# A change to a kernel

A Trainium2 kernel in raw Bass. Each change is traced through the code before it is run; then its result is given, and at the end why.

## The inputs

From the reference program:

~~~python
D_MODEL = 1024
BATCH = 1
SEQ = 2048
DEPTH = 1
DEC_BATCH = 8
DEC_SEQ = 4
PAST_LEN = 16384
PAGE_SIZE = 128
M_HEADS = 4
M_QK_DIM = 64
M_V_DIM = 128
M_WIDTH = M_HEADS * M_V_DIM
M_CHUNK = 128
FORGET_BIAS = 3.0
A_HEADS = 8
A_KV_HEADS = 2
A_GROUP = A_HEADS // A_KV_HEADS
A_HEAD_DIM = 64
A_WIDTH = A_HEADS * A_HEAD_DIM
WINDOW = 128
ROPE_THETA = 10000.0
D_FF = 2816
CONV_W = 3
EPS = 1e-6
SPLIT_SIZES = (M_HEADS * M_QK_DIM, M_HEADS * M_QK_DIM, M_WIDTH, M_WIDTH, M_HEADS, M_HEADS,
               A_WIDTH, A_KV_HEADS * A_HEAD_DIM, A_KV_HEADS * A_HEAD_DIM, 2 * D_MODEL)
D_IN_PROJ = sum(SPLIT_SIZES)
kernel_name = "hybrid_mlstm_swa_convffn_step"
F32 = jnp.float32
_drawn_inputs = setup_inputs
def setup_inputs(seed: int = 0) -> dict:
    key = jax.random.key(seed)
    ks = jax.random.split(key, 24)
    nrm = jax.random.normal
    D = D_MODEL
    return {
        "x_prompt": nrm(ks[0], (BATCH, SEQ, D), F32),
        "x_sample": nrm(ks[1], (DEC_BATCH, DEC_SEQ, D), F32),
        "state_mlstm_C": 0.5 * nrm(ks[2], (DEPTH, DEC_BATCH, M_HEADS, M_QK_DIM, M_V_DIM), F32),
        "state_mlstm_n": 0.5 * nrm(ks[3], (DEPTH, DEC_BATCH, M_HEADS, M_QK_DIM), F32),
        "state_mlstm_m": nrm(ks[4], (DEPTH, DEC_BATCH, M_HEADS), F32),
        "cache_swa_k": nrm(ks[5], (DEPTH, DEC_BATCH, WINDOW, A_KV_HEADS, A_HEAD_DIM), F32),
        "cache_swa_v": nrm(ks[6], (DEPTH, DEC_BATCH, WINDOW, A_KV_HEADS, A_HEAD_DIM), F32),
        "state_ffn_conv": nrm(ks[7], (DEPTH, DEC_BATCH, CONV_W - 1, 2 * D_FF), F32),
        "g_mix": 1.0 + 0.05 * nrm(ks[8], (DEPTH, D), F32),
        "w_in": nrm(ks[9], (DEPTH, D, D_IN_PROJ), F32) * D ** -0.5,
        "b_igate": 0.1 * nrm(ks[10], (DEPTH, M_HEADS), F32),
        "b_fgate": FORGET_BIAS + 0.5 * nrm(ks[11], (DEPTH, M_HEADS), F32),
        "g_mhead": 1.0 + 0.05 * nrm(ks[12], (DEPTH, M_HEADS, M_V_DIM), F32),
        "a_sinks": 0.5 * nrm(ks[13], (DEPTH, A_KV_HEADS, A_GROUP), F32),
        "w_a": nrm(ks[14], (DEPTH, M_WIDTH, D), F32) * M_WIDTH ** -0.5,
        "w_b": nrm(ks[15], (DEPTH, A_WIDTH, D), F32) * A_WIDTH ** -0.5,
        "w_out": nrm(ks[16], (DEPTH, D, D), F32) * D ** -0.5,
        "g_ffn": 1.0 + 0.05 * nrm(ks[17], (DEPTH, D), F32),
        "w_up": nrm(ks[18], (DEPTH, D, 2 * D_FF), F32) * D ** -0.5,
        "w_conv": nrm(ks[19], (DEPTH, CONV_W, 2 * D_FF), F32) * CONV_W ** -0.5,
        "b_conv": 0.02 * nrm(ks[20], (DEPTH, 2 * D_FF), F32),
        "w_down": nrm(ks[21], (DEPTH, D_FF, D), F32) * D_FF ** -0.5,
        "g_final": 1.0 + 0.05 * nrm(ks[22], (D,), F32),
    }
def setup_inputs(seed=0):
    import zlib
    import numpy as np
    out = dict(_drawn_inputs(seed))
    spreads = {}
    factors = {'g_mhead': 3.567, 'a_sinks': 122.508, 'b_conv': 3.761}
    for name, (base, spread) in spreads.items():
        noise = np.random.default_rng([zlib.crc32(name.encode()), seed]).standard_normal(out[name].shape)
        drawn = base * np.exp(spread * noise) if base else spread * noise
        out[name] = __import__('jax').numpy.asarray(drawn.astype(out[name].dtype))
    for name, factor in factors.items():
        out[name] = (out[name] * factor).astype(out[name].dtype)
    return out
~~~

## The kernel

This version passes the check below. Parts that the changes do not touch are left out, as marked.

~~~python
import math
from contextlib import ExitStack
import concourse.bass as bass
from concourse import mybir
F32 = mybir.dt.float32
F32R = mybir.dt.float32r
ALU = mybir.AluOpType
ACT = mybir.ActivationFunctionType
AX = mybir.AxisListType
P = 128
D = 1024
KT = D // P
# ... lines 13 to 21 left out
FF = 2816
FT = FF // P
# ... lines 24 to 67 left out
def project_phase(nc, a, scratch, ctx, ev, sb, pb, next_ev):
# ... lines 69 to 74 left out
    low, high = scratch["low"], scratch["high"]
# ... lines 76 to 79 left out
    raw = [k8(low[:, 2112 * i:2112 * i + 2112]) for i in range(WRAWS)]
# ... lines 81 to 92 left out
    xs, blank = sb("a_xs", [P, KT, SAMP]), low[:, 6400:6625]
    sout = [low[:, 6400:6528], low[:, 6528:6656], high[:, 9232:9360], sb("a_sout", [P, 66])[:]]
# ... lines 95 to 112 left out
    def _(sp):
# ... lines 114 to 146 left out
        def ahead():
# ... lines 148 to 150 left out
            sp.dma_start(low[:, 0:KT * TB].rearrange("p (k t) -> p k t", k=KT), xns[:, :, 0:TB]).then_inc(next_ev("gx_in"), 16)
            for u in range(GRAWS):
                at = KT * TB + KT * P * u
                sp.dma_start(k8(low[:, at:at + KT * P]), a["w_mix"][:, :, C_MO + P * u:C_MO + P * u + P]
# ... lines 155 to 375 left out
MO = 4
# ... lines 377 to 394 left out
def mixer_phase(nc, a, scratch, ctx, ev, sb, pb, next_ev):
# ... lines 396 to 402 left out
    low, high = scratch["low"], scratch["high"]
# ... lines 404 to 411 left out
    K = lambda name, r=P: cst[0:r, CAT[name][0]:CAT[name][1]]
# ... lines 413 to 467 left out
    raw = [low[:, KT * TB + KT * P * i:KT * TB + KT * P * i + KT * P] for i in range(GRAWS)]
    wh = [sb(f"gwh{i}", [P, KT * P], F32R) for i in range(GWS)]
    wl = [sb(f"gwl{i}", [P, KT * P], F32R) for i in range(GWS)]
    xs = low[:, 0:KT * TB]
# ... lines 472 to 1532 left out
LAST = FT - GT * GROUPS
SPANS = 5
TB = (SEQ + SAMP) // SPANS
MO = 4
SGN = MO + 2 * KT
RAWS = 3
PAIRS = 3
START = (0, 696, 1392, SEQ + SAMP)
WIDE = 348
END = PAIRS - 1
WIDTH = [(START[p + 1] - START[p]) // 2 for p in range(PAIRS)]
# ... lines 1544 to 1547 left out
TILE = list(range(GT * GROUPS, FT)) + list(range(GT * GROUPS))
# ... lines 1549 to 1572 left out
def plan():
# ... lines 1574 to 1576 left out
    for p in range(PAIRS):
        at = 0
        for part in range(len(PARTS)):
            stop = FT if part + 2 >= len(PARTS) else BEGIN[part + 1] + 1
            for r in range(at, stop):
                units += [("q", FT * p + r, j) for j in range(NQ)]
# ... lines 1583 to 1593 left out
QC = [[FIRST[AT["q", n, j]] for j in range(NQ)] for n in range(FT * PAIRS)]
# ... lines 1595 to 1597 left out
def banks():
    bank, before, count, at = [], [], [0] * 8, 0
    for v, (kind, b, i) in enumerate(PLAN):
# ... lines 1601 to 1605 left out
        elif kind == "down":
# ... lines 1607 to 1609 left out
        before.append([count[m] for m in mine])
# ... lines 1611 to 1619 left out
def pair_at(v):
    kind, n, _ = PLAN[v]
    return n if kind == "down" else n // FT
# ... lines 1623 to 1630 left out
def chunk_of_pair(e):
    v, _ = CHUNK[e]
    kind, n, i = PLAN[v]
    return FIRST[AT["down", 0, i]] if kind == "down" else QC[n % FT][i]
# ... lines 1635 to 1640 left out
def posts():
    out = {}
    for n in range(FT * PAIRS):
        v = behind(n)
        steps = (("c12", "taps1"), ("taps0",), (), (), ("product",), ("high",), ("low",))
        if PLAN[v][0] == "down":
            steps = (("c12", "taps1"), ("taps0", "product"), ("high", "low"))
# ... lines 1648 to 1665 left out
def ffn_phase(nc, a, scratch, ctx, ev, sb, pb, next_ev):
# ... lines 1667 to 1672 left out
    low, high = scratch["low"], scratch["high"]
    eps, spare = sb("f_eps", [P, 1]), sb("f_spare", [P, 1])
    gffn, gfin = sb("f_gffn", [P, KT]), sb("f_gfin", [P, KT])
    cst = sb("f_cst", [P, BLOCKS, FT, 16])
    oc = sb("f_oc", [P, BLOCKS, FT, 20])
# ... lines 1678 to 1681 left out
    with ExitStack() as early:
        es = lambda n, s, d=F32: early.enter_context(nc.sbuf_tensor(n, s, d))
        es("f_gap", [P, 2 * XT - KT * TB * 3 - 2 * TB * (KT - 1)])
        xspan = [k8(low[:, 0:KT * TB]), es("f_xspan", [P, KT, TB])]
# ... lines 1686 to 1697 left out
    xres = low[:, 0:KT * W2].rearrange("p (k t) -> p k t", k=KT)
    at = KT * W2
    ones, taps = low[:, at:at + P], low[:, at + P:at + P + 8 * FT].rearrange("p (f c) -> p f c", f=FT)
# ... lines 1701 to 1727 left out
    def shifted(p, flat, t, j):
        w = WEND if p == END else 2 * WIDTH[p]
# ... lines 1730 to 1735 left out
    def pieces(p, t, h):
        w = WIDTH[p]
# ... lines 1738 to 1741 left out
    pair_of = lambda n: n // FT
    sum_done = lambda n, w: 4 * n + SUM_ORDER.index(w) + 1
    tile_of = lambda n: TILE[n % FT]
# ... lines 1745 to 1748 left out
    def chunk_ready(engine, e):
# ... lines 1750 to 1753 left out
        elif kind == "down":
# ... lines 1755 to 1794 left out
    for _p in range(1, PAIRS):
# ... lines 1796 to 1800 left out
    for _n in range(FT):
# ... lines 1802 to 1811 left out
    for _p in range(1, PAIRS):
        _n = FT * _p
# ... lines 1814 to 1817 left out
    fin_sum = {AT["q", FT * p + 1, 6]: p - 1 for p in range(1, PAIRS)}
    fin_root = {AT["q", FT * p + 2, 0]: p - 1 for p in range(1, PAIRS)}
    fin_invert = {AT["q", FT * p + 2, 1]: p - 1 for p in range(1, PAIRS)}
# ... lines 1821 to 1823 left out
    xres_at = {AT["q", FT * p + 3 + j, 2]: (p, j) for p in range(1, PAIRS) for j in range(2)}
    xres_at.update({AT["q", 3, j]: (0, j) for j in range(2)})
    issue = {}
    for e in range(len(CHUNK)):
# ... lines 1828 to 1836 left out
        early = 8 if kind == "down" else 9 if n <= FT else 11
# ... lines 1838 to 1840 left out
        elif n >= FT:
# ... lines 1842 to 1850 left out
    def _(sp):
# ... lines 1852 to 1864 left out
        def load_role(n, name):
# ... lines 1866 to 1870 left out
            elif name in ("a11", "a12", "s3"):
                wait(sp, "h_lo", KT * SPANS)
            elif n == 1:
# ... lines 1874 to 1876 left out
            if 0 < n <= FT:
# ... lines 1878 to 1921 left out
        def stage_in(p, k):
# ... lines 1923 to 1926 left out
            elif k == 0:
                sp.wait_ge(ev("xn_out"), 128 if p == 1 else 160)
                sp.wait_ge(ev("conv0"), FT * p)
                sp.wait_ge(ev("conv1"), FT * p)
                sp.wait_ge(ev("tail_ready"), 2 * FT * p)
            elif k == 1 and p > 1:
                sp.wait_ge(ev("y_ready"), KT * (p - 1))
            wait(sp, "x_lo", 3 * (n - 1))
            w2 = 2 * WIDTH[p]
            dst = stage[n % 2].rearrange("p (h t) -> p h t", h=2)[:, :, 0:w2]
# ... lines 1937 to 1942 left out
        def xres_in(p, j):
# ... lines 1944 to 1948 left out
            w2 = 2 * WIDTH[p]
            sp.dma_start(xres[:, MO * j:MO * j + MO, 0:w2], xrs[:, MO * j:MO * j + MO, START[p]:START[p + 1]]).then_inc(ev(f"xres_in{j}"), 16)
        for o in range(1, 4):
            gates_in(0, o)
        for v, (kind, b, i) in enumerate(PLAN):
            for item in issue.get(v, ()):
                if item[0] == "unit":
                    load_unit(item[1])
                elif item[0] == "down":
                    load_down(item[1])
                elif item[0] == "parts":
# ... lines 1960 to 2003 left out
        sp.wait_ge(ev("tail_ready"), 2 * FT * PAIRS)
# ... lines 2005 to 2017 left out
    def _(pe):
        def product(out, e0, K, xhi, xlo, start=True, stop=True, low=None, at=0, last=0):
# ... lines 2020 to 2025 left out
            for lo, hi in ((0, K - last), (K - last, K)):
                for k in range(lo, hi):
                    if k % 4 == 0:
                        ready(e0 + k // 4, "w_hi", "hi_in")
                    if low:
                        wait(pe, low, at + k + 1)
# ... lines 2032 to 2043 left out
        def final_sum(p):
            w = WIDTH[p]
# ... lines 2046 to 2051 left out
        for v, (kind, b, i) in enumerate(PLAN):
            if kind in ("branch", "down"):
                if kind == "branch" and i == 0 and b > 0:
                    wait(pe, "h_lo", KT * (b + 1))
                for s in range(2):
# ... lines 2057 to 2063 left out
                    if kind == "branch":
                        product(ps[n][:, 0:TB], FIRST[v] + s, MO, lambda k: hh[:, MO * s + k, :], lambda k: hl[:, MO * s + k, :],
                                low="h_lo" if v == 0 else None, at=MO * s)
                    else:
                        part, w = i // KT, WIDTH[b]
                        g0 = FT * b + BEGIN[part]
# ... lines 2070 to 2072 left out
                        product(ps[n][:, 0:w], FIRST[v], PARTS[part], lambda k: cut(0, k), lambda k: cut(1, k),
                                start=not seeded(v))
            elif kind == "out":
# ... lines 2076 to 2079 left out
                product(ps[n][:, 0:TB], FIRST[v], KT, lambda k: mh[:, k, :], lambda k: ml[:, k, :],
                        low="mixed_lo" if i == 0 else None, at=KT * b, last=2 if i == 0 else 0,
                        start=not seeded(v))
            else:
                n, p = b, pair_of(b)
                w, (name, x, bank) = WIDTH[p], PRODUCTS[i]
                if n % FT == 0 and i == 0:
# ... lines 2087 to 2091 left out
                elif i == 1:
                    wait(pe, "q7_ready", n)
                elif i == 2:
                    wait(pe, "b_seeded", n + 1)
                elif i == 4:
                    wait(pe, "d_seeded", n + 1)
                elif i == 5:
                    wait(pe, "e_seeded", n + 1)
                elif i == 6:
                    wait(pe, "c22_ready", n + 1)
                j = XT_AT[x]
                product(ps[bank][:, 0:w], FIRST[v], 4, lambda k: xth[:, j, k, 0:w], lambda k: xtl[:, j, k, 0:w],
# ... lines 2104 to 2112 left out
    def _(act):
# ... lines 2114 to 2149 left out
        def prep_high(p, k):
            n, w = 4 * p + k, WIDTH[p]
# ... lines 2152 to 2157 left out
            elif k == 0:
                act.wait_ge(ev("mm_done"), group_done(FT * p - 1, NQ - 1))
            act.activation(xth[:, 0, k, 0:w], st[:, 0, 0:w], ACT.Copy).then_inc(ev("x_hi"), 1)
            act.activation(xth[:, 1:3, k, 0:w], st[:, 1, 0:2 * w].rearrange("p (j t) -> p j t", j=2), ACT.Copy).then_inc(ev("x_hi"), 1)
        def prep_sums_high(p, k):
            n, w = 4 * p + k, WIDTH[p]
            act.wait_ge(ev("t_ready"), n + 1)
            act.activation(xth[:, 3:7, k, 0:w], tsum[:, :, 0:w], ACT.Copy).then_inc(ev("x_hi"), 1)
        def first_seed(n):
            w = WIDTH[pair_of(n)]
# ... lines 2168 to 2172 left out
        def seventh(n):
            w = WIDTH[pair_of(n)]
# ... lines 2175 to 2177 left out
        def next_seeds(n):
            w = WIDTH[pair_of(n)]
# ... lines 2180 to 2187 left out
        def c11(n):
            w = WIDTH[pair_of(n)]
# ... lines 2190 to 2200 left out
        def kept_in(v, s):
            kind, p, i = PLAN[v]
            return xspan[p % 2][:, i, :] if kind == "out" else xres[:, i % KT, WIDTH[p] * s:WIDTH[p] * s + WIDTH[p]]
# ... lines 2204 to 2219 left out
        def scaled(n, s):
# ... lines 2221 to 2224 left out
            wait(act, "hid_ready" if s else "g_lo", n)
# ... lines 2226 to 2228 left out
        def gelu(n):
            w2 = 2 * WIDTH[pair_of(n)]
            act.wait_ge(ev("conv0"), n + 1)
            act.activation(c[0][:, 0:w2], c[0][:, 0:w2], ACT.Gelu).then_inc(ev("gelu_ready"), 1)
        def g_high(n):
            p = pair_of(n)
            w2 = 2 * WIDTH[p]
            act.wait_ge(ev("hid_ready"), n + 1)
            if n >= SLOTS_G:
                old = n - SLOTS_G
                act.wait_ge(ev("mm_done"), last_down(pair_of(old), part_of(old % FT)))
            act.activation(gh[n % SLOTS_G][0][:, 0:w2], c[0][:, 0:w2], ACT.Copy).then_inc(ev("g_hi"), 1)
        def final_square(p, x):
            k, s = x // 2, x % 2
            w = WIDTH[p]
# ... lines 2244 to 2248 left out
        def final_root(p):
            w = WIDTH[p]
# ... lines 2251 to 2253 left out
        def weighted(k):
            act.wait_ge(ev("fsq_ready"), 2 * KT * END + 2 * k + 2)
            t = xres[:, k, 0:2 * WIDTH[END]]
# ... lines 2257 to 2266 left out
        for v, (kind, b, i) in enumerate(PLAN):
            if kind == "q":
                if i == 1:
                    first_seed(b)
                elif i == 2:
                    seventh(b)
                elif i == 3:
                    next_seeds(b)
                elif i == 4:
# ... lines 2276 to 2282 left out
            for name, n in post.get(v, ()):
# ... lines 2284 to 2287 left out
                if name == "product":
# ... lines 2289 to 2336 left out
    def _(dve):
# ... lines 2338 to 2343 left out
        def weight_sum(n, w):
# ... lines 2345 to 2350 left out
            elif w == 2:
# ... lines 2352 to 2354 left out
            elif w == 3:
# ... lines 2356 to 2387 left out
        def prep_sums(p, k):
            n, w = 4 * p + k, WIDTH[p]
# ... lines 2390 to 2393 left out
            if k == 0 and p > 0:
                dve.wait_ge(ev("g_lo"), FT * p)
# ... lines 2396 to 2402 left out
        def prep_lows(p, k):
            n, w = 4 * p + k, WIDTH[p]
            st = stage[n % 2].rearrange("p (h t) -> p h t", h=2)
            dve.wait_ge(ev("x_hi"), 3 * n + 1)
            dve.tensor_tensor(xtl[:, 0, k, 0:w], st[:, 0, 0:w], xth[:, 0, k, 0:w].bitcast(F32), ALU.subtract).then_inc(ev("x_lo"), 1)
            dve.wait_ge(ev("x_hi"), 3 * n + 2)
            dve.tensor_tensor(xtl[:, 1:3, k, 0:w], st[:, 1, 0:2 * w].rearrange("p (j t) -> p j t", j=2), xth[:, 1:3, k, 0:w].bitcast(F32),
                              ALU.subtract).then_inc(ev("x_lo"), 1)
            dve.wait_ge(ev("x_hi"), 3 * n + 3)
            dve.tensor_tensor(xtl[:, 3:7, k, 0:w], tsum[:, :, 0:w], xth[:, 3:7, k, 0:w].bitcast(F32), ALU.subtract).then_inc(ev("x_lo"), 1)
        def c22(n):
            dve.wait_ge(ev("mm_done"), group_done(n, 4))
            dve.wait_ge(ev("q7_ready"), n + 1)
            wait(dve, "conv1", n)
            wait(dve, "tail_ready", 2 * n)
            for t, f in pieces(pair_of(n), u[1], 1):
                ins = dve.tensor_tensor(t, f(value), f(ps[3]), ALU.subtract)
            ins.then_inc(ev("c22_ready"), 1)
        def c21(n):
            dve.wait_ge(ev("mm_done"), group_done(n, 5))
            for t, f in pieces(pair_of(n), u[1], 0):
                ins = dve.tensor_tensor(t, f(ps[4]), f(value), ALU.add)
            ins.then_inc(ev("c21_ready"), 1)
        def taps_of(n, s):
            p, f = pair_of(n), tile_of(n)
            tap = lambda j: taps[:, f, 4 * s + j:4 * s + j + 1]
            dve.wait_ge(ev(f"scaled{s}"), n + 1)
            dve.wait_ge(ev(f"head{s}"), n + 1)
            for o, t in shifted(p, c[s], u[s], 1):
                ins = dve.scalar_tensor_tensor(o, t, tap(1), o, ALU.mult, ALU.add)
            ins.then_inc(ev(f"tap{s}"), 1)
            dve.wait_ge(ev(f"tap{s}"), n + 1)
            for o, t in shifted(p, c[s], u[s], 0):
                ins = dve.scalar_tensor_tensor(o, t, tap(0), o, ALU.mult, ALU.add)
            ins.then_inc(ev(f"conv{s}"), 1)
        def product(n):
            w2 = 2 * WIDTH[pair_of(n)]
            dve.wait_ge(ev("gelu_ready"), n + 1)
            dve.wait_ge(ev("conv1"), n + 1)
            dve.tensor_tensor(c[0][:, 0:w2], c[0][:, 0:w2], c[1][:, 0:w2], ALU.mult).then_inc(ev("hid_ready"), 1)
        def g_low(n):
            w2 = 2 * WIDTH[pair_of(n)]
            dve.wait_ge(ev("g_hi"), n + 1)
            hi, lo = gh[n % SLOTS_G]
            dve.tensor_tensor(lo[:, 0:w2], c[0][:, 0:w2], hi[:, 0:w2].bitcast(F32), ALU.subtract).then_inc(ev("g_lo"), 1)
        def final_invert(p):
            w = WIDTH[p]
            dve.wait_ge(ev("frt_ready"), 2 * p + 2)
            t = facc.rearrange("p (s t) -> p s t", s=2)[:, :, 0:w]
            dve.reciprocal(t, t).then_inc(ev("finv_ready"), 1)
            dve.wait_ge(ev("finv_ready"), p + 1)
        def y_normed(p, k):
            w = WIDTH[p]
            two = lambda t: t.rearrange("p (s t) -> p s t", s=2)
            t = two(xres[:, k, 0:2 * w])
            dve.scalar_tensor_tensor(t, t, gfin[:, k:k + 1], two(facc)[:, :, 0:w], ALU.mult, ALU.mult).then_inc(ev("y_ready"), 1)
        h_low(0, 0)
        w_low(0)
        w_low(1)
        for k in range(1, KT):
            h_low(0, k)
        dve.memset(ones, 1.0)
        dve.memset(eps[:], EPS)
        dve.memset(oc[:], 0.0).then_inc(ev("fones_ready"), 1)
        for e in range(2, FIRST[2]):
            w_low(e)
        split = FIRST[2]
        residuals = 0
        for v, (kind, b, i) in enumerate(PLAN):
            if kind == "q":
                if i == 5:
                    c22(b)
                elif i == 6:
                    c21(b)
            names = post.get(v, ())
            for n, w in sums_at.get(v, ()):
                weight_sum(n, w)
            for e in range(split, split_until(v)):
                w_low(e)
            split = max(split, split_until(v))
            for name, n in names:
                if name == "taps1":
# ... lines 2485 to 2491 stand in the diff
            if kind == "branch":
                wait(dve, "sg_ready", KT * b + i + 1)
                dve.wait_ge(ev("mm_done"), DONE[v] - 1)
                dve.tensor_tensor(gate_tile(i, 0), gate_tile(i, 0), ps[BANK[v][0]][:, 0:TB], ALU.mult).then_inc(ev(f"ps_read{BANK[v][0]}"), 1)
                if i:
                    mixed_low(b, i - 1)
                dve.wait_ge(ev("mm_done"), DONE[v])
                dve.tensor_tensor(gate_tile(i, 1), gate_tile(i, 1), ps[BANK[v][1]][:, 0:TB], ALU.mult).then_inc(ev(f"ps_read{BANK[v][1]}"), 1)
                if b > 0 and 2 <= i < 6:
                    if i == 2:
                        invert(b - 1)
                    for k in (2 * i - 4, 2 * i - 3):
                        x_normed(b - 1, k)
            elif kind == "out":
                if i == 0:
                    mixed_low(b, KT - 1)
                    residuals += len(span_halves(b))
                    dve.wait_ge(ev("xr_in"), 16 * residuals)
                if not seeded(v):
                    dve.wait_ge(ev("mm_done"), DONE[v])
                    t = xspan[b % 2][:, i, :]
                    dve.tensor_tensor(t, ps[BANK[v][0]][:, 0:TB], t, ALU.add).then_inc(ev(f"ps_read{BANK[v][0]}"), 1)
                if b + 1 < SPANS and 3 <= i < 7:
                    for k in (2 * i - 6, 2 * i - 5):
                        if k < MO:
                            h_gate(b + 1, k)
                        h_low(b + 1, (k + MO) % KT)
            elif kind == "down":
                part, o = i // KT, i % KT
                w = WIDTH[b]
                if part == 0 and o % MO == 0:
                    dve.wait_ge(ev(f"xres_in{o // MO}"), 16 * (b + 1))
                for s in range(0 if seeded(v) else 2):
                    dve.wait_ge(ev("mm_done"), DONE[v] - 1 + s)
                    t = xres[:, o, w * s:w * s + w]
                    dve.tensor_tensor(t, ps[BANK[v][s]][:, 0:w], t, ALU.add).then_inc(ev(f"ps_read{BANK[v][s]}"), 1)
            if v in span4_at:
                if v == min(span4_at):
                    invert(SPANS - 1)
                for k in span4_at[v]:
                    x_normed(SPANS - 1, k)
            if v in prep_low:
                prep_lows(*prep_low[v])
            if v in prep_at:
                prep_sums(*prep_at[v])
            if v in fin_invert:
                final_invert(fin_invert[v])
            if v in fin_y:
                y_normed(*fin_y[v])
        final_invert(END)
        w = WIDTH[END]
        two = lambda t: t.rearrange("p (s t) -> p s t", s=2)
        for k in range(KT):
            dve.wait_ge(ev("y_weighted"), k + 1)
            t = two(xres[:, k, 0:2 * w])
            dve.tensor_tensor(t, t, two(facc)[:, :, 0:w], ALU.mult).then_inc(ev("y_ready"), 1)
    @block.gpsimd
    def _(pool):
        def copy(dst, src):
            unit = ones[:, 0:1] if len(src.shape) == 2 else (ones[:, 0:1, None] if len(src.shape) == 3 else ones[:, 0:1, None, None])
            return pool.tensor_tensor(dst, src, unit.to_broadcast(list(src.shape)), ALU.mult)
        def mix(b, o):
            for i in range(2):
                evacuated(pool, AT["branch", b, o], i)
            pool.tensor_tensor(gate_tile(o, 0), gate_tile(o, 0), gate_tile(o, 1), ALU.add).then_inc(ev("mixed"), 1)
        def total(b, o):
            wait(pool, "sq_ready", KT * b + o + 1)
            if o:
                wait(pool, "acc_ready", KT * b + o)
                pool.tensor_tensor(acc, acc, sq[o % 2], ALU.add).then_inc(ev("acc_ready"), 1)
            else:
                wait(pool, "st_done", b)
                copy(acc, sq[0]).then_inc(ev("acc_ready"), 1)
        def head(n, s):
            p, f = pair_of(n), tile_of(n)
            wait(pool, f"conv{s}", n)
            if n % FT == 0:
                wait(pool, "x_lo", 12 * (p + 1))
            ins = copy(u[s][:, 0:2], oc[:, 1, f, 2 * s:2 * s + 2])
            if p == END:
                ins = copy(by_half(u[s], 0), cst[:, :, f, 8 * s:8 * s + 8].rearrange("p h (s j) -> p h s j", s=BS))
            ins.then_inc(ev(f"head{s}"), 1)
        def tail(n, s):
            p, f = pair_of(n), tile_of(n)
            pool.wait_ge(ev("c22_ready" if s else "c12_ready"), n + 1)
            pool.wait_ge(ev(f"head{s}"), n + 1)
            w = WEND if p == END else 2 * WIDTH[p]
            ins = copy(oc[:, 1, f, 2 * s:2 * s + 2], u[s][:, w:w + 2])
# ... lines 2580 to 2585 stand in the diff
            wait(pool, "fsq_ready", 2 * KT * p + x + 1)
            t = facc[:, WIDE * s:WIDE * s + w]
            if k:
                wait(pool, "facc_ready", 2 * KT * p + x - 1)
                pool.tensor_tensor(t, t, fsq[x % 2][:, 0:w], ALU.add).then_inc(ev("facc_ready"), 1)
            else:
                wait(pool, "y_ready", KT * p)
                copy(t, fsq[x % 2][:, 0:w]).then_inc(ev("facc_ready"), 1)
        pool.wait_ge(ev("fones_ready"), 1)
        for v, (kind, b, i) in enumerate(PLAN):
            if kind == "branch":
                mix(b, i)
            elif kind == "out":
                total(b, i)
            if v == AT["q", 0, 0]:
                for s in (1, 0):
                    head(0, s)
            for name, n in post.get(v, ()):
                if name == "c12":
                    for s in (1, 0):
                        tail(n, s)
# ... lines 2607 to 2612 stand in the diff
                for x in (2 * (i % KT), 2 * (i % KT) + 1):
                    final_total(END, x)
def build(nc, a):
    scratch = {
        "normed": nc.dram_tensor("xn_rows", [P, KT, (CHUNKS + 1) * P], F32).ap(),
        "rows": nc.dram_tensor("proj_rows", [CHUNKS + 1, P, WROW], F32).ap(),
        "mixed": nc.dram_tensor("mixer_rows", [P, KT, SEQ + SAMP], F32).ap(),
        "maxima": nc.dram_tensor("chunk_maxima", [CHUNKS, MH * P], F32).ap(),
        "gates": nc.dram_tensor("gate_rows", [SPANS, SGN, P, TB], F32).ap(),
        "x_res": nc.dram_tensor("x_rows", [P, KT, SEQ + SAMP], F32).ap(),
        "x_norm": nc.dram_tensor("xn_ffn_rows", [P, KT, SEQ + SAMP], F32).ap(),
        "up_parts": nc.dram_tensor("up_parts", [FT, 4, 2, P, QUAD], F32).ap(),
        "down_parts": nc.dram_tensor("down_parts", [len(PARTS) * KT, 2, P, QUAD], F32).ap(),
    }
    def events_of(tag):
        events = {}
        def ev(name):
            if name not in events:
                events[name] = nc.alloc_semaphore(tag + name)
            return events[name]
        return ev, events
    (ev_a, all_a), (ev_m, all_m), (ev_f, _) = (events_of(t) for t in ("a_", "m_", "f_"))
    def phase(program, ev, next_ev):
        with ExitStack() as ctx:
            program(nc, a, scratch, ctx, ev, lambda n, s, d=F32: ctx.enter_context(nc.sbuf_tensor(n, s, d)),
                    lambda n, s: ctx.enter_context(nc.psum_tensor(n, s, F32)), next_ev)
    with ExitStack() as outer:
        for name, width in (("low", 2 * KT * TB), ("high", HIGH), ("ghd", MO)):
            scratch[name] = outer.enter_context(nc.sbuf_tensor("both_" + name, [P, width], F32))
        phase(project_phase, ev_a, ev_m)
        nc.clear_and_free_semaphores(list(all_a.values()))
        nc.all_engine_barrier()
        phase(mixer_phase, ev_m, ev_f)
        nc.clear_and_free_semaphores(list(all_m.values()))
        nc.all_engine_barrier()
        phase(ffn_phase, ev_f, None)
def kernel(**inputs):
    import numpy as np
    import concourse.bacc as _bacc
    from concourse.bass_utils import run_bass_kernel_spmd as _run
    g = {k: np.asarray(v) for k, v in inputs.items()}
    f = np.float32
    x = np.zeros((CHUNKS + 3, P, KT, P), f)
    x[:CHUNKS] = g["x_prompt"][0].reshape(CHUNKS, P, KT, P).transpose(0, 3, 2, 1)
    xs = g["x_sample"].reshape(SAMP, D)
    x[CHUNKS, :, :, :SAMP] = xs.reshape(SAMP, KT, P).transpose(2, 1, 0)
    xb = np.concatenate([g["x_prompt"][0].reshape(BLOCKS, PT, D), xs.reshape(BLOCKS, BS * STEPS, D)], 1)
    xb = xb.transpose(0, 2, 1).reshape(BLOCKS, KT, P, T)
    w = g["w_in"][0].reshape(KT, P, -1).transpose(1, 0, 2)
    wmix = np.concatenate([w[..., 0:1536], w[..., 1544:2312], w[..., 1536:1544]], -1)
    def tiled(w, k):
        w = w.reshape(k, P, -1, P).transpose(2, 1, 0, 3)
        return w.reshape(w.shape[0], P, k * P)
    gate = tiled(g["w_in"][0][:, 2312:], KT).reshape(2, KT, P, KT * P).transpose(1, 0, 2, 3)
    br = np.stack([tiled(g["w_a"][0], 4), tiled(g["w_b"][0], 4)], 1)
    up = tiled(g["w_up"][0], KT).reshape(2, FT, P, KT * P).transpose(1, 0, 2, 3)
    dn = g["w_down"][0]
    w_dn = np.stack([tiled(dn[i * GT * P:(i + 1) * GT * P], GT) for i in range(GROUPS)])
    w_dl = tiled(dn[GROUPS * GT * P:], LAST)
    taps = np.concatenate([g["w_conv"][0], g["b_conv"]], 0).reshape(4, 2, FT, P).transpose(2, 3, 1, 0).reshape(FT, P, 8)
    state = g["state_ffn_conv"][0].reshape(BLOCKS, BS, 2, 2, FT, P).transpose(0, 4, 5, 3, 1, 2).reshape(BLOCKS, FT, P, 16)
    pos = np.zeros((CHUNKS + 2, P), np.int32)
    pos[:CHUNKS] = np.arange(SEQ).reshape(CHUNKS, P)
    pos[CHUNKS, :SAMP] = 16384 + np.arange(SAMP) % STEPS
    inv = np.power(f(10000.0), -(np.arange(0, HD, 2).astype(f) / f(HD)), dtype=f)
    ang = (pos.astype(f)[..., None] * inv).astype(f).astype(np.float64)
    cos, sin = np.cos(ang).astype(f), np.sin(ang).astype(f)
    rope = np.stack([np.concatenate([cos, cos], -1), np.concatenate([-sin, sin], -1)], 2)
    ins = {
        "x": x, "xb": xb, "consts": _C, "rope": rope, "w_mix": wmix, "w_gate": gate, "w_br": br,
        "w_out": tiled(g["w_out"][0], KT), "w_up": up, "w_dn": w_dn, "w_dl": w_dl, "taps": taps, "conv_state": state,
        "g_mix": g["g_mix"][0].reshape(KT, P).T, "g_ffn": g["g_ffn"][0].reshape(KT, P).T,
        "g_final": g["g_final"].reshape(KT, P).T,
        "b_igate": g["b_igate"][0], "b_fgate": g["b_fgate"][0], "a_sinks": g["a_sinks"].reshape(-1),
        "g_mhead": g["g_mhead"].reshape(-1),
        "cache_k": g["cache_swa_k"][0].reshape(SEQS, WIN, P).transpose(1, 0, 2),
        "cache_v": g["cache_swa_v"][0].reshape(SEQS, WIN, P).transpose(1, 0, 2),
        "state_cn": np.concatenate([g["state_mlstm_C"][0], g["state_mlstm_n"][0][..., None]], -1).transpose(1, 2, 0, 3),
        "state_m": np.repeat(g["state_mlstm_m"][0], STEPS, 0),
    }
    outs = {"o_pk": (P, P), "o_pv": (P, P), "o_pcn": (MH, DK, DA), "o_pm": (1, MH),
            "o_sk": (SEQS, WIN, P), "o_sv": (SEQS, WIN, P), "o_scn": (MH, DK, SEQS, DA),
            "o_sm": (SEQS, MH), "o_conv": (BLOCKS + 1, FT, P, 20), "o_y": (BLOCKS, KT, P, T)}
# ... lines 2696 to 2716 left out
~~~

## The check

Each version is built for the chip and then run in the instruction-level simulator with its race detector on. The run must end, and the outputs must be finite and agree with the reference within bounds. A version can fail by a data race, a semaphore race, a deadlock, NaN or inf, wrong values, a read of memory that it has not written, or a refusal by the build. The simulator fills memory that was never written with NaN and refuses most reads of bytes that still belong to an earlier tile.

## Change 1, to the kernel above

~~~diff
--- before.py
+++ after.py
@@ -2485,7 +2485,7 @@
                     taps_of(n, 1)
                 elif name == "taps0":
                     taps_of(n, 0)
-                elif name == "product":
+                elif name == "product" and n >= FT:
                     product(n)
                 elif name == "low":
                     g_low(n)
@@ -2580,6 +2580,11 @@
             if p == END:
                 ins = copy(oc[:, :, f, 4 + 8 * s:12 + 8 * s].rearrange("p h (s j) -> p h s j", s=BS), by_half(u[s], STEPS))
             ins.then_inc(ev("tail_ready"), 1)
+        def first_product(n):
+            w2 = 2 * WIDTH[0]
+            pool.wait_ge(ev("gelu_ready"), n + 1)
+            pool.wait_ge(ev("conv1"), n + 1)
+            pool.tensor_tensor(c[0][:, 0:w2], c[0][:, 0:w2], c[1][:, 0:w2], ALU.mult).then_inc(ev("hid_ready"), 1)
         def final_total(p, x):
             k, s = x // 2, x % 2
             w = WIDTH[p]
@@ -2607,6 +2612,8 @@
                     if n + 1 < FT * PAIRS:
                         for s in (0, 1):
                             head(n + 1, s)
+                if name == "product" and n < FT:
+                    first_product(n)
             for p, x in fin_sq.get(v, ()):
                 final_total(p, x)
             if kind == "down" and b == END and i // KT + 1 == len(PARTS):
~~~

### Trace

1. Hunk by hunk.
 - Vector dispatch: `elif name == "product" and n >= FT:` drops `product(n)` for n = 0..21.
 - New gpsimd helper `first_product(n)`: waits `gelu_ready` and `conv1`, multiplies `c[0]` by `c[1]` over `2 * WIDTH[0]` = 696 columns, increments `hid_ready`.
 - Gpsimd dispatch: `if name == "product" and n < FT` calls the helper, after the `c12` branch in the same loop.
 No allocation, PSUM bank or shape changes.

2. Operand legality and names. `c` is also used by the vector closures, and nothing in the printed gpsimd body rebinds it. A 696-column fp32 row is 2784 bytes, more than a 2 KiB PSUM bank. The declaration of `c` is left out, but its use at that width points to SBUF, which GPSIMD may access. For n < 22 `pair_of(n)` is 0, so `WIDTH[0]` = (696 - 0) / 2 = 348 is the right width. The skipped name on the vector engine falls to `elif name == "low"` and matches nothing there.

3. Is the data around the product still ordered? Writers: `gelu` on ACT writes `c[0]` and raises `gelu_ready`; `taps_of(n, 1)` writes `c[1]` and raises `conv1`. Both are awaited at n + 1. Readers: `g_high` has `act.wait_ge(ev("hid_ready"), n + 1)`, and `g_low` waits `g_hi` at n + 1, hence after the product. Overwriters: `wait(act, "hid_ready" if s else "g_lo", n)` covers both halves of the next tile. The Trainium skill's page on the GPSIMD engine warns that consecutive Pool instructions are no barrier between cores; each core here handles its own partitions, and the inputs come from other engines through semaphores. No race comes from this place.

4. Can two engines' increments of `hid_ready` meet one wait? Pool would supply 1..22 and DVE 23 onward. `product(22)` needs `gelu_ready` 23, hence `conv0` 23, hence `scaled(22, 0)`, hence `g_lo` 22, `g_hi` 22 and finally `hid_ready` 22. The chain puts all Pool increments before DVE's first one.

5. Pool queue for an early trip, n = 0. The post step `c12` runs `tail(0, 1)`, `tail(0, 0)`, then `head(1, 0)` and `head(1, 1)`. A head waits `wait(pool, f"conv{s}", n)`, so `conv0` and `conv1` at 1, both from DVE taps. These do not need the product. `first_product(0)` follows, waits for `gelu(0)`, and that needs only `conv0` 1. The same holds for n = 10: `head(11, s)` waits convs at 11, and 11 % 22 is not 0, so no further wait applies. These trips progress.

6. Last trip, n = 21. Does `head(22, s)` ask for more? `if n + 1 < FT * PAIRS` gives 22 < 66, so it runs. Here n % FT == 0, and p = 1, so `wait(pool, "x_lo", 12 * (p + 1))` waits for `x_lo` 24. In `steps`, both printed forms place `c12` in the first step and `product` in a later one (fifth, or second for down units). Thus on Pool `head(22, 0)` stands before `first_product(21)`. GPSIMD's queue is strict FIFO according to the Trainium skill's PSUM page, so the product cannot overtake the blocked head.

7. Who raises `x_lo` to 24? `prep_lows(p, k)` increments three times per k, with four k per pair (`n = 4 * p + k`), so 12 per pair. Values 13..24 come from pair 1. Its third increment waits `x_hi` at 3n + 3, which comes from `prep_sums_high`, itself waiting `t_ready` n + 1, the output of `prep_sums`. And `prep_sums(1, 0)` holds `if k == 0 and p > 0:` `dve.wait_ge(ev("g_lo"), FT * p)`, that is `g_lo` 22.

8. Who raises `g_lo` to 22? `g_low(21)`, after `g_hi` 22, which `g_high(21)` raises only after `hid_ready` 22. The twenty-second increment now comes from `first_product(21)` on Pool, queued behind `head(22, 0)`. The cycle is closed: head(22) → `x_lo` 24 → `prep_sums(1, 0)` → `g_lo` 22 → `g_high(21)` → `hid_ready` 22 → `first_product(21)` → head(22). Formerly DVE raised this increment without going through Pool.

9. Could anything break it? The rest of `posts` (lines 1648 to 1665) is left out; the printed steps fix the order of `c12` and `product`. The `wait` helper's body is also unprinted, but a real wait at 24 is what its arguments ask. DVE no longer has any product for n < 22 that could supply the missing count.

10. Weighing. Data ordering, semaphore ownership and operands hold; the circular wait at the boundary between pair 0 and pair 1 depends on no timing and arises on every schedule. The forecast is a hang at tile 21, met before any output of the feed-forward phase is complete.

Verdict before the run: it deadlocks (chance of passing: 4 in 100).

### Result

The version deadlocked.

~~~text
DeadlockException: Deadlock detected!
simulate(): machine quiescent with 8 timeline(s) still parked — deadlock:
  Core 0: ACT waits for PL, PL waits for DVE, DVE waits for ACT.
  Core 0: ACT is stuck at I-31461 (EventSemaphore, just before kernel.py:2240): f_hid_ready (Sem203) is 21 and must be >= 22. PL I-38614 (TensorTensor, kernel.py:2587) would add 1, but comes 4 instructions after I-38608, where PL is stuck; 44 more instructions would add to it.
  Core 0: PL is stuck at I-38608 (TensorTensor, kernel.py:2552): f_x_lo (Sem116) is 12 and must be >= 24. DVE I-36258 (TensorTensor, kernel.py:2407) would add 1, but comes 8 instructions after I-36243, where DVE is stuck; 23 more instructions would add to it.
  Core 0: DVE is stuck at I-36243 (TensorTensor, kernel.py:2447): f_g_hi (Sem204) is 21 and must be >= 22. ACT I-31462 (Activation, kernel.py:2240) would add 1, but comes 1 instruction after I-31461, where ACT is stuck; 44 more instructions would add to it.
  Core 0: PE is stuck at I-21166 (EventSemaphore, just before kernel.py:2033): f_ps_read7 (Sem187) is 22 and must be >= 23. ACT I-31464 (Activation, kernel.py:2219) would add 1, but comes 2 instructions after I-31461, where ACT is stuck; 73 more instructions would add to it.
  Core 0: SP is stuck at I-13571 (DMACopy, kernel.py:1864): f_w_lo (Sem124) is 354 and must be >= 355. DVE I-36245 (TensorTensor, kernel.py:2343) would add 1, but comes 1 instruction after I-36243, where DVE is stuck; 139 more instructions would add to it.
~~~

## Trying a fix

Steps 6 to 8 found this. PL at `f_x_lo` 12 of 24 is `head(22, 0)`; DVE at `f_g_hi` 21 of 22 is `g_low(21)`; ACT at `f_hid_ready` 21 of 22 is `g_high(21)`. The repair must put `first_product(21)` before both heads of tile 22.

~~~diff
--- before.py
+++ after.py
@@ -2610,9 +2610,12 @@
                     for s in (1, 0):
                         tail(n, s)
-                    if n + 1 < FT * PAIRS:
+                    if n + 1 < FT * PAIRS and n + 1 != FT:
                         for s in (0, 1):
                             head(n + 1, s)
                 if name == "product" and n < FT:
                     first_product(n)
+                    if n + 1 == FT:
+                        for s in (0, 1):
+                            head(n + 1, s)
             for p, x in fin_sq.get(v, ()):
                 final_total(p, x)
~~~

`tail(21, s)` still raises `tail_ready` to 44 for `stage_in(1, 0)`; then the product frees `g_high(21)`, `g_low(21)` and pair 1's preparation, which frees the heads. Each head is still issued once, so its counts stay. `head(44, s)` needs no move, since DVE makes that product. The left-out rest of `posts` could place another Pool wait between the two steps, but the printed steps make that unlikely. Chance of passing: 90 in 100.

The patched version passed the check.

The run confirms that all 22 first-pair products can stay on Pool; the patched version was not run on a chip. The patch cures the fault. It gives up only issuing tile 22's two heads before product 21. "The repair must put `first_product(21)` before both heads" is too strong: leaving that one product on DVE would also break the cycle. The forecast guessed at the left-out rest of `posts`, as it said.

## Why change 1 failed

A semaphore increment that an in-order queue is to supply cannot stand behind a wait in that queue which needs it. The Trainium skill's PSUM page gives GPSIMD's queue as strict FIFO. In the starting kernel the same head wait was harmless, because DVE's own `product(21)` raised `hid_ready` with Pool parked. A chip would hang too: these are real semaphore waits in in-order queues (not run).

The trace in hindsight. The forecast was right. Step 6 decided it, by setting the wait in `head(22, 0)` ahead of `first_product(21)` on Pool; steps 7 and 8 hold and closed the cycle. The 44 further increments in the message match n = 22 to 65.

The trace closes the cycle through the `prep_sums(1, 0)` wait on `g_lo`; the message finds DVE parked earlier in its queue, in `g_low(21)`, a shorter path to the same cycle. Step 2 inferred SBUF for `c` from its width, its declaration being left out. Step 9 noted the unprinted `wait` helper and rest of `posts`; the message settles that the wait at 24 is real and that the head precedes the product on Pool. The patched version's pass bears out step 4, that two engines may share `hid_ready` here.

To carry over. When an instruction that raises a semaphore moves to another in-order engine, follow every wait queued ahead of it there back to its sources, especially at a boundary trip where an `n % FT == 0` wait appears, and check that none needs the moved increment.
